# A change to a kernel

A Trainium2 kernel in Tile. Each change is traced through the code before it is run; then its result is given, and at the end why.

## The inputs

From the reference program:

~~~python
D_MODEL = 1024
BATCH = 1
SEQ = 1024
DEPTH = 1
GDN_HEADS = 4
GDN_DK = 128
GDN_DV = 128
GDN_CONV = 4
GDN_CHUNK = 64
MLSTM_HEADS = 4
MLSTM_DK = 128
MLSTM_DV = 128
MLSTM_CHUNK = 64
NSA_HEADS = 8
NSA_GROUPS = 2
NSA_HPG = NSA_HEADS // NSA_GROUPS
NSA_DH = 64
CMP_BLOCK = 32
CMP_STRIDE = 16
SEL_BLOCK = 64
SEL_TOPN = 4
WINDOW = 512
Q_BLOCK = 128
REL_BUCKETS = 32
REL_MAX_DIST = 128
N_BRANCH = 3
BRANCH_W = 512
D_FF = -(-8 * D_MODEL // (3 * 256)) * 256
PLE_DIM = 256
EPS = 1e-6
NEG = -1e30
FORCE_SCORE = 1e4
IN_SIZES = [
    GDN_HEADS * GDN_DK, GDN_HEADS * GDN_DK, GDN_HEADS * GDN_DV, GDN_HEADS * GDN_DV, GDN_HEADS, GDN_HEADS,
    MLSTM_HEADS * MLSTM_DK, MLSTM_HEADS * MLSTM_DK, MLSTM_HEADS * MLSTM_DV, MLSTM_HEADS * MLSTM_DV, MLSTM_HEADS, MLSTM_HEADS,
    NSA_HEADS * NSA_DH] + [NSA_GROUPS * NSA_DH] * 6 + [NSA_HEADS * 3, N_BRANCH * D_MODEL]
D_IN = sum(IN_SIZES)
kernel_name = "hybrid_gdn_mlstm_nsa_block"
~~~

The reference program's inputs, by name, type and shape:

~~~text
x: float32 [1, 1024, 1024]
p: float32 [1, 1, 1024, 256]
rel_bias: float32 [32, 8]
norm_mix: float32 [1, 1024]
w_in: float32 [1, 1024, 8488]
conv_w: float32 [1, 4, 1536]
gdn_a_log: float32 [1, 4]
gdn_dt_bias: float32 [1, 4]
gdn_norm: float32 [1, 128]
mlstm_b_i: float32 [1, 4]
mlstm_b_f: float32 [1, 4]
mlstm_norm: float32 [1, 128]
nsa_q_norm: float32 [1, 64]
nsa_k_norm: float32 [1, 3, 64]
nsa_cmp_pe: float32 [1, 2, 32, 64]
nsa_w_cmp: float32 [1, 2, 32, 64, 64]
w_branch: float32 [1, 3, 512, 1024]
w_out: float32 [1, 1024, 1024]
norm_ffn: float32 [1, 1024]
w_ffn_in: float32 [1, 1024, 5632]
w_ffn_out: float32 [1, 2816, 1024]
norm_ple: float32 [1, 1024]
w_ple_gate: float32 [1, 1024, 1024]
w_ple_proj: float32 [1, 256, 1024]
~~~

## The kernel

This version passes the check below. Parts that the changes do not touch are left out, as marked.

~~~python
import math
from contextlib import ExitStack
import numpy as np
import concourse.bass as bass
import concourse.tile as tile
from concourse import mybir
from concourse._compat import with_exitstack
from concourse.ap import AP
F32 = mybir.dt.float32
F32R = mybir.dt.float32r
I32 = mybir.dt.int32
AF = mybir.ActivationFunctionType
OP = mybir.AluOpType
AX = mybir.AxisListType
P = 128
S = 1024
D = 1024
NT = S // P
KC = D // P
DFF = 2816
NFP = DFF // 256
W_BUFS = 4, 5
NORM_LAG = 6.0
A_BUFS = {"u": 8, "x": 6, "c": 10}
B_BUFS = 10
L_BUFS = 71
ATT_RATE = 3.8
ATT_POOL = ()
MG_ATT = 10
U_AT = 9
X_PARTS = 2
COMBINE_LAG = 8.0
GATES_AHEAD = 4
X_AHEAD = 4
EPS = 1e-6
NEG = -1e30
BIG = 1e9
_CONST_COLS = {}
_SETUP_COLS = {}
def _bucket(dist):
    d = np.maximum(dist, 0)
    df = np.maximum(d, 1).astype(np.float64)
    large = 16 + np.floor(np.log(df / 16) / math.log(8.0) * 16 + 1e-9 * (d > 16)).astype(np.int64)
    large = np.minimum(large, 31)
    return np.where(d < 16, d, large)
def _constants():
    f = np.float32
    cols, early = [], []
    def add(name, a, setup=False):
        a = np.asarray(a, f).reshape(P, -1)
        to, at = (early, _SETUP_COLS) if setup else (cols, _CONST_COLS)
        at[name] = (sum(c.shape[1] for c in to), a.shape[1])
        to.append(a)
    m = np.arange(P)
    add("ident", np.eye(P))
    add("flip", np.eye(P)[::-1], True)
    same = (m[:, None] // 64) == (m[None] // 64)
    add("blk", same)
    add("tri", same & (m[:, None] <= m[None]), True)
    sel = np.zeros((P, 4, P))
    sel[:64, 0] = 1
    sel[64:, 1] = 1
    sel[63, 2] = 1
    sel[127, 3] = 1
    add("sel", sel, True)
    j = m[:, None] % 64
    i = np.arange(64)[None]
    add("stacki", j == i)
    add("cmask", np.where(i >= j, 0.0, NEG))
    def lev(r, c, s):
        return (r // (2 * s) == c // (2 * s)) & ((r // s) % 2 == 0) & ((c // s) % 2 == 1)
# ... lines 72 to 76 left out
    add("far", far)
    t = np.arange(S).reshape(NT, P).T
    cur = t // 64
    jj = np.arange(16)[None, None]
# ... lines 81 to 86 left out
    def onehot(dist, shift):
        b = _bucket(dist)
        o = np.zeros((33, dist.size), f)
        o[b.ravel(), np.arange(dist.size)] += 1.0
        if shift:
            o[31] -= 1.0
        neg = dist.ravel() < 0
        o[:32, neg] = 0.0
        o[32] = np.where(neg, NEG, 0.0)
        return o
    y = np.arange(384)
    near = onehot(255 - y, True)
    b, q = np.meshgrid(np.arange(16), np.arange(128), indexing="ij")
    cmp_ = onehot(992 - (16 * q + b), False)
    return np.concatenate(cols, 1), np.concatenate(early, 1), np.concatenate([near, cmp_], 1)
_C128, _CSET, _C33 = _constants()
def _rows(w):
    return w.reshape(-1, P, w.shape[1]).transpose(1, 0, 2)
_MG = ([0, 1, 2], [3, 4, 5], [6, 7], [8, 9], [10, 11])
def _blocks(w_in, w_branch, w_out, w_ffn_in, w_ffn_out, w_ple_gate, w_ple_proj):
    out = []
    def cols(w, *cs):
        out.append(np.concatenate([_rows(w[:, c:c + n]) for c, n in cs], 2).reshape(P, -1))
    out.append(w_ple_proj.reshape(2, P, D).transpose(1, 0, 2).reshape(P, -1))
    rows = np.zeros((D, 256), w_in.dtype)
    for dst, src, n in ((0, 2048, 4), (4, 4108, 4), (8, 2052, 4), (12, 4104, 4), (16, 5392, 24)):
        rows[:, dst:dst + n] = w_in[:, src:src + n]
    cols(rows, (0, 256))
    def gates(b):
        cols(w_in, (5416 + 256 * b, 256))
    for h in range(4):
        c = 128 * h
        cols(w_in, (c, 128), (512 + c, 128))
# ... lines 120 to 128 left out
    for b in _MG[4]:
        gates(b)
    wc = w_branch[2].reshape(2, 4, 64, D).transpose(1, 0, 2, 3).reshape(512, D)
    for w in (w_branch[0], w_branch[1], wc):
        cols(w, (0, 512))
# ... lines 134 to 157 left out
    chan = [a[n].reshape(8, P).T for n in ("norm_mix", "norm_ffn", "norm_ple")]
# ... lines 159 to 175 left out
_CH = {"mix": (0, 8), "ffn": (8, 8), "ple": (16, 8), "conv": (24, 48), "gdn": (72, 1), "mls": (73, 1),
       "pe": (74, 64), "rowb": (138, 1)}
def bc(ap, shape):
    return ap.to_broadcast(list(shape))
_HALF = range(0, 4), range(4, 8)
class Trunk:
    def __init__(self, ctx, tc, x, p, w, relb, chan, rowp, wcmp, c128, cset, c33, out, dbg=None):
        self.tc, self.nc, self.ctx = tc, tc.nc, ctx
        self.x, self.p, self.w, self.relb, self.chan_d, self.rowp_d = x, p, w, relb, chan, rowp
        self.wcmp, self.c128_d, self.cset_d, self.c33_d, self.out = wcmp, c128, cset, c33, out
        self.dbg = dbg or {}
        self.sides = []
        self.u2 = {}
        self.pe_time, self.lagging = 0.0, []
        self.flags = set()
        self.nblk, self.keys, self.credit = 0, {}, 0.0
    def mm(self, out, lhsT, rhs, start=True, stop=True):
        self.nc.tensor.matmul(out, lhsT, rhs, start=start, stop=stop)
    def tr(self, out, in_):
        n = in_.shape[0]
        self.nc.tensor.transpose(out, in_, self.ident[:n, :n])
    def a4(self, name, dt=F32, tag="c"):
        return self.apool.tile([P, 1032], dt, tag=tag, name=name, bufs=A_BUFS[tag])
    def b2(self, name, dt=F32):
        return self.bpool.tile([P, 512], dt, tag="b", name=name, bufs=B_BUFS)
    def s2(self, name):
        return self.stage.tile([P, 512], F32, tag="s", name=name)
    def l2(self, name, dt=F32, pool=None):
        return (pool or self.late).tile([P, 512], dt, tag="l", name=name)
    def ahead(self, names, depth, load):
        queue, got = list(names), {}
        def get(name):
            while queue and (name not in got or len(got) <= depth):
                n = queue.pop(0)
                got[n] = load(n)
            return got.pop(name)
        return get
    def small(self, name, shape, dt=F32, bufs=None):
        return self.spool.tile(list(shape), dt, tag=name, name=name, **({"bufs": bufs} if bufs else {}))
    def ps(self, name, tag="sd"):
        return self.psum.tile([P, 512], F32, tag=tag, name=name, bufs=self.psbufs[tag])
    def dump(self, name, ap, col=None):
        if name in self.dbg:
            d = self.dbg[name]
            self.nc.sync.dma_start(d if col is None else d[col], ap)
    def rsqrt(self, x, tag, y=None):
        nc = self.nc
        shp = list(x.shape)
        y = y if y is not None else self.small("rsq_y" + tag, shp)
        t = self.small("rsq_t" + tag, shp)
        nc.vector.tensor_scalar(y.bitcast(I32), x.bitcast(I32), -0.5, 1597463007.0, OP.mult, OP.add)
        for _ in range(3):
            nc.vector.tensor_tensor(t, y, y, OP.mult)
            nc.vector.scalar_tensor_tensor(t, t, -0.5, x, OP.mult, OP.mult)
            nc.vector.scalar_tensor_tensor(y, t, 1.5, y, OP.add, OP.mult)
        return y
    def rsqrt_col(self, x, tag):
        nc = self.nc
        y = self.small("rsq_y" + tag, [P, 1], bufs=2)
        t = self.small("rsq_t" + tag, [P, 1], bufs=2)
        nc.vector.tensor_scalar(y.bitcast(I32), x.bitcast(I32), -0.5, 1597463007.0, OP.mult, OP.add)
        c = 1.0
        for _ in range(3):
            nc.vector.scalar_tensor_tensor(t, y, x, y, OP.mult, OP.mult)
            nc.vector.scalar_tensor_tensor(y, t, -3.0 / (c * c), y, OP.add, OP.mult)
            c = -0.5 * c ** 3
        return y, c
    def split(self, hi, lo, src, scale=None):
        nc = self.nc
        if scale is None:
            nc.scalar.activation(hi, src, AF.Copy)
            nc.vector.tensor_tensor(lo, src, hi.bitcast(F32), OP.subtract)
        else:
            nc.scalar.activation(hi, src, AF.Copy, scale=scale)
            nc.vector.scalar_tensor_tensor(lo, src, scale, hi.bitcast(F32), OP.mult, OP.subtract)
    def later(self, lag, fn):
        self.lagging.append((self.pe_time + lag, fn))
    def passed(self, us):
        self.pe_time += us
        while self.lagging and self.lagging[0][0] <= self.pe_time:
            self.lagging.pop(0)[1]()
    def advance(self, n):
        self.credit += n
        n = int(self.credit)
        self.credit -= n
        while n > 0 and self.sides:
            moved = False
            for g in list(self.sides):
                try:
                    r = next(g)
                except StopIteration:
                    self.sides.remove(g)
                    moved = True
                    continue
                if r != "wait":
                    moved = True
                    n -= 1
                    if n <= 0:
                        break
            if not moved:
                return
    def drain_sides(self):
        while self.sides:
            before = len(self.sides)
            moved = False
            for g in list(self.sides):
                try:
                    if next(g) != "wait":
                        moved = True
                except StopIteration:
                    self.sides.remove(g)
                    moved = True
            assert moved, "sides wait for each other"
    def need(self, *flags):
        while not all(f in self.flags for f in flags):
            yield "wait"
    def run_blocks(self, blocks, rate, both=0, first=None):
        nc = self.nc
        n = len(blocks)
        where = []
        for _, key, *_ in blocks:
            if key is None or key not in self.keys:
                self.keys[key] = self.nblk
                self.nblk += 1
            where.append(self.nblk - 1 if key is None else self.keys[key])
        def load(i):
            if i < n:
                self.raw[i] = []
                for q in range(4):
                    t = self.wpool.tile([P, 512], F32, tag="wraw", name="wraw", bufs=W_BUFS[0])
                    nc.sync.dma_start(t, self.w[where[i], :, q * 512:q * 512 + 512])
                    self.raw[i].append(t)
        def halve(i):
            if i < n:
                parts = self.raw.pop(i)
                if len(blocks[i]) > 2:
                    parts = blocks[i][2](parts)
                self.wsplit[i] = []
                for t in parts:
                    hi = self.wpool.tile([P, 512], F32R, tag="whi", name="whi", bufs=W_BUFS[1])
                    lo = self.wpool.tile([P, 512], F32R, tag="wlo", name="wlo", bufs=W_BUFS[1])
                    nc.scalar.activation(hi, t, AF.Copy)
                    eng = nc.vector if len(blocks[i]) == 2 and len(self.wsplit[i]) % 2 < both else nc.gpsimd
                    eng.tensor_tensor(lo, t, hi.bitcast(F32), OP.subtract)
                    self.wsplit[i].append((hi, lo))
        self.raw, self.wsplit = {}, {}
        load(0)
        if first:
            first()
            with self.tc.issue_after(self.squared):
                halve(0)
        else:
            halve(0)
        load(1)
        for i, (fn, *_) in enumerate(blocks):
            halve(i + 1)
            load(i + 2)
            for _ in fn(self.wsplit.pop(i)):
                self.advance(rate)
    @staticmethod
    def wcols(wb, kcs, kc, cs):
        o = kc * (2048 // kcs) + cs.start
        return tuple(t[:, o % 512:o % 512 + cs.stop - cs.start] for t in wb[o // 512])
    def chan_block(self, u, evac, ncols=2, kcs=KC, hfs=(0, 1), halves_first=False):
        def gen(wb):
            order = [(ct, hf) for ct in range(ncols) for hf in hfs]
            if halves_first:
                order = [(ct, hf) for hf in hfs for ct in range(ncols)]
            for ct, hf in order:
                cs = slice(ct * P, ct * P + P)
                ps = self.ps("mm", "mm")
                for kc in range(kcs):
                    uh, ul = u(kc, hf)
                    wh, wl = self.wcols(wb, kcs, kc, cs)
                    self.mm(ps, wh, uh, kc == 0, False)
                    self.mm(ps, wh, ul, False, False)
                    self.mm(ps, wl, uh, False, kc == kcs - 1)
                    if kc % 2 == 1 and kc < kcs - 1:
                        yield
                evac(ct, hf, ps)
                self.passed(kcs * 0.64)
                yield
        return gen
    def tok_block(self, u, evac, kcs=KC, nsplit=1, tts=range(NT)):
        def gen(wb):
            n = 2048 // kcs // nsplit
            for tt in tts:
                for s in range(nsplit):
                    ps = self.ps("mm", "mm")
                    cs = slice(s * n, s * n + n)
                    for kc in range(kcs):
                        uh, ul = u(kc, tt)
                        wh, wl = self.wcols(wb, kcs, kc, cs)
                        self.mm(ps[:, :n], uh, wh, kc == 0, False)
                        self.mm(ps[:, :n], uh, wl, False, False)
                        self.mm(ps[:, :n], ul, wh, False, kc == kcs - 1)
                        if kc == 3 and kcs > 4:
                            yield
                    evac(tt, s, ps)
                    self.passed(kcs * n / 800)
                    yield
        return gen
    def norm_rows(self, src, tt, xn, tag):
        nc = self.nc
        sq = self.small("nr_ssq" + tag, [P, 1], bufs=3)
        self.squared = nc.scalar.activation(xn, src, AF.Square, scale=D ** -0.5, accum_out=sq).ins
        nc.vector.tensor_scalar(sq, sq, EPS, None, OP.add)
        r, c = self.rsqrt_col(sq, "nr" + tag)
        nc.vector.tensor_scalar(xn, src, r, c, OP.mult, OP.mult)
    def to_channels(self, xns, hf, gain, name, tag="sd"):
        res = []
        for kc in range(KC):
            ps = self.ps("trx", tag)
            for q in range(4):
                self.tr(ps[:, q * P:q * P + P], xns[q][:, kc * P:kc * P + P])
            t = self.upool.tile([P, 1024], F32R, tag="u", name=name) if hf else self.a4(name, F32R, "u")
            hi, lo = t[:, 0:512], t[:, 512:1024]
            self.split(hi, lo, ps, gain[:, kc:kc + 1])
            res.append((hi, lo))
        return res
    def setup(self):
        nc = self.nc
        self.ident = self.cpool.tile([P, P], F32, name="ident")
        ch = self.cpool.tile([P, self.chan_d.shape[1]], F32, name="chan")
        self.chan = {k: ch[:, o:o + n] for k, (o, n) in _CH.items()}
        self.xts = [self.a4("xt")[:, :D] for _ in range(NT)]
        nc.scalar.dma_start(self.ident, self.c128_d[:, :P])
        for tt in range(4):
            self.fetch_x(tt)
        nc.scalar.dma_start(ch, self.chan_d)
    def fetch_x(self, tt):
        w = D // X_PARTS
        for i in range(0, D, w):
            self.nc.sync.dma_start(self.xts[tt][:, i:i + w], self.x[tt * P:tt * P + P, i:i + w])
    def setup2(self):
        nc = self.nc
        self.pts = [self.b2("pt") for _ in range(4)]
        for i in range(4):
            nc.sync.dma_start(self.pts[i][:, :].rearrange("p (t c) -> p t c", t=2),
                              self.p[256 * i:256 * i + 256].rearrange("(t p) c -> p t c", p=P))
        for tt in range(4, NT):
            self.fetch_x(tt)
        c = self.spool.tile([P, self.c128_d.shape[1] - P], F32, name="c128")
        nc.sync.dma_start(c, self.c128_d[:, P:])
        for k, (o, n) in _CONST_COLS.items():
            if k != "ident":
                setattr(self, k, c[:, o - P:o - P + n])
        self.qm = self.qm.rearrange("p (s c) -> p s c", c=64)
        c = self.a4("cset", tag="x")
        nc.sync.dma_start(c[:, :self.cset_d.shape[1]], self.cset_d)
        for k, (o, n) in _SETUP_COLS.items():
            setattr(self, k, c[:, o:o + n])
        self.selm = self.sel.rearrange("p (s c) -> p s c", c=P)
        self.uh, self.xns = {}, {}
        self.norm_x(0)
    def norm_x(self, hf):
        self.xns[hf] = []
        for tt in _HALF[hf]:
            xn = self.a4("xn", tag="x")[:, :D]
            self.norm_rows(self.xts[tt], tt, xn, "x")
            self.xns[hf].append(xn)
    def split_u(self, hf):
        self.uh[hf] = self.to_channels(self.xns.pop(hf), hf, self.chan["mix"], "u")
    def load_gains(self):
        nc = self.nc
        rp = self.b2("rowp")
        nc.sync.dma_start(rp[:, :260], bc(self.rowp_d, [P, 260]))
        coef = self.coef = self.small("coef", [P, 8])
        nc.scalar.activation(coef[:, 0:4], rp[:, 0:4], AF.Exp)
        nc.vector.tensor_scalar(coef[:, 0:4], coef[:, 0:4], -1.0, None, OP.mult)
        nc.vector.memset(coef[:, 4:8], -1.0)
        gk = self.gk = self.small("gk", [P, 3, 64])
        nc.vector.tensor_tensor(gk, rp[:, 68:260].rearrange("p (i d) -> p i d", d=64),
                                bc(rp[:, 4:68].unsqueeze(1), [P, 3, 64]), OP.mult)
        nc.vector.tensor_scalar(gk, gk, 0.125, None, OP.mult)
    def u(self, kc, hf):
        hi, lo = self.uh[hf][kc]
        return hi, lo
    def utok(self, kc, tt):
        hi, lo = self.uh[tt // 4][kc]
        s = slice((tt % 4) * P, (tt % 4) * P + P)
        return hi[:, s], lo[:, s]
    def gates_block(self):
        nc = self.nc
        rows = self.a4("gaterows", tag="x")
        bias = self.small("rowbias", [P, 1])
        def evac(ct, hf, ps):
            if hf == 0:
                self.tc.keep_in_program_order(
                    nc.vector.tensor_tensor(bias, self.chan["rowb"], self.rowscale, OP.mult))
            nc.scalar.activation(rows[:40, hf * 512:hf * 512 + 512], ps[:40], AF.Identity,
                                 bias=bias[:40], scale=self.rowscale[:40])
            if hf == 1:
                self.flags.add("rows")
        self.gaterows = rows
        return self.chan_block(self.u, evac, ncols=1)
    def gates_side(self):
        nc = self.nc
        sm = self.small
        yield from self.need("rows")
        ps = self.ps("gtr")
        for tt in range(NT):
# ... lines 478 to 485 left out
        nc.scalar.activation(az, az, AF.Exp, scale=-1.0)
# ... lines 487 to 502 left out
        ps = self.ps("gcum")
# ... lines 504 to 524 left out
        ps = self.ps("mtr")
# ... lines 526 to 533 left out
        ps = self.ps("mtr2")
# ... lines 535 to 538 left out
        ps = self.ps("msel")
# ... lines 540 to 574 left out
        nc.scalar.activation(emt, mt, AF.Exp, scale=-1.0)
# ... lines 576 to 584 left out
    def row_bcast(self, col, name):
        nc = self.nc
        d = self.b2(name + "_d")
        d3 = d[:, :].rearrange("p (t c) -> p t c", c=64)
        nc.gpsimd.tensor_tensor(d3, bc(self.stacki.unsqueeze(1), [P, NT, 64]),
                                bc(col.unsqueeze(2), [P, NT, 64]), OP.mult)
        ps = self.ps(name)
        self.mm(ps, self.blk, d)
        return ps
    def gdn_blocks(self, h):
        nc = self.nc
        st = self.gd[h] = {}
        def evac(which):
            def f(ct, hf, ps):
                n = which[ct]
                sl = slice(hf * 512, hf * 512 + 512)
                if n == "z":
                    if hf == 0:
                        st["z"] = self.a4("zs", tag="x")
                    nc.scalar.activation(st["z"][:, sl], ps, AF.Tanh, scale=0.5)
                    nc.vector.scalar_tensor_tensor(st["z"][:, sl], st["z"][:, sl], 1.0, ps, OP.add, OP.mult)
                else:
                    if hf == 0:
                        st[n] = self.a4("x" + n, tag="x")
                        nc.gpsimd.memset(st[n][:, 0:3], 0.0)
                    nc.scalar.activation(st[n][:, 3 + hf * 512:3 + hf * 512 + 512], ps, AF.Copy)
                if hf == 1:
                    self.flags.add(("g", h, n))
            return f
        return [(self.chan_block(self.u, evac("qk")), None), (self.chan_block(self.u, evac("vz")), None)]
    def conv_silu(self, xs, tap, name):
        nc = self.nc
        w = self.chan["conv"].rearrange("p (t k) -> p t k", k=4)[:, tap]
        y = self.a4(name)[:, :S]
        nc.vector.tensor_scalar(y, xs[:, 3:3 + S], w[:, 3:4], None, OP.mult)
        for k in range(3):
            nc.vector.scalar_tensor_tensor(y, xs[:, k:k + S], w[:, k:k + 1], y, OP.mult, OP.add)
        t = self.a4("ct")[:, :S]
        nc.scalar.activation(t, y, AF.Tanh, scale=0.5)
        nc.vector.scalar_tensor_tensor(y, t, 1.0, y, OP.add, OP.mult)
        return y
    def four_tr(self, src, name, tag="sd"):
        ps = self.ps(name, tag)
        for q in range(4):
            self.tr(ps[:, q * P:q * P + P], src[:, q * P:q * P + P])
        return ps
    def gdn_solve(self, h):
# ... lines 632 to 634 left out
        H = range(2)
# ... lines 636 to 643 left out
        for w, src in enumerate((kT, qT)):
# ... lines 645 to 660 left out
        for hf in H:
# ... lines 662 to 676 left out
        for hf in H:
# ... lines 678 to 682 left out
        for hf in H:
# ... lines 684 to 699 left out
        V, W = r3(self.b2("gV")), r3(self.b2("gW"))
        ps = self.ps("lev1")
# ... lines 702 to 704 left out
        for hf in H:
# ... lines 706 to 711 left out
        for e in range(1, 6):
# ... lines 713 to 715 left out
            Q = r3(self.b2("gQ"))
# ... lines 717 to 721 left out
            if e < 5:
# ... lines 723 to 727 left out
                W = W2
            V2 = r3(self.b2("gV"))
            nc.vector.tensor_tensor(V2, V, r3(ps), OP.add)
            V = V2
# ... lines 732 to 743 left out
        for hf in H:
# ... lines 745 to 747 left out
        st.update(V=V, za=za, wT=wT, vt=vt, kd=kd, qT=qT)
        self.flags.add(("gs", h))
    def gdn_scan(self, h):
# ... lines 751 to 753 left out
        H = range(2)
# ... lines 755 to 763 left out
        for tt in range(NT):
# ... lines 765 to 787 left out
        s2 = self.small("g_s2", [P, NT])
# ... lines 789 to 795 left out
        for hf in H:
# ... lines 797 to 800 left out
        for hf in H:
# ... lines 802 to 809 left out
    def mls_blocks(self, h):
        nc = self.nc
        st = self.ml[h] = {}
        def evac(which):
            def f(ct, hf, ps):
                n = which[ct]
                sl = slice(hf * 512, hf * 512 + 512)
                if hf == 0:
                    st[n] = self.a4("m" + n, tag="x")
                if n == "o":
                    nc.scalar.activation(st[n][:, sl], ps, AF.Tanh, scale=0.5)
                else:
                    nc.scalar.activation(st[n][:, sl], ps, AF.Copy, scale=128 ** -0.5 if n == "k" else 1.0)
                if hf == 1:
                    self.flags.add(("m", h, n))
            return f
        return [(self.chan_block(self.u, evac("qk")), None), (self.chan_block(self.u, evac("vo")), None)]
    def mls_side(self, h):
        nc = self.nc
        st = self.ml[h]
        H = range(2)
# ... lines 831 to 837 left out
        E = self.b2("mE")
# ... lines 839 to 842 left out
        ps = self.ps("mqk")
# ... lines 844 to 850 left out
        for hf in H:
# ... lines 852 to 857 left out
        for hf in H:
# ... lines 859 to 861 left out
        C = self.small("mC", [P, 129], bufs=2)
        nc.gpsimd.memset(C, 0.0)
        num = self.a4("mnum")[:, :].rearrange("p (t c) -> p t c", c=129)
        for tt in range(NT):
            ops = self.ps("mops")
            for e in range(2):
# ... lines 868 to 871 left out
                if c < 15:
# ... lines 873 to 876 left out
                    C = C2
# ... lines 878 to 886 left out
        sq = self.a4("m_sq")
# ... lines 888 to 898 left out
        for hf in H:
# ... lines 900 to 903 left out
        for hf in H:
# ... lines 905 to 916 left out
        def q_evac(g):
            def f(tt, s, ps):
                t = self.s2("nq")
                nc.vector.tensor_copy(t[:, :256], ps[:, :256])
                nc.sync.dma_start(self.nq[tt, :, 256 * g:256 * g + 256], t[:, :256])
                sq = t[:, 256:]
                nc.scalar.activation(sq, ps[:, :256], AF.Square)
                nc.vector.tensor_reduce(st["qss"][:, tt, 4 * g:4 * g + 4], sq.rearrange("p (h d) -> p h d", d=64), AX.X, OP.add)
                if tt == 7:
                    self.flags.add(("nq", g))
            return f
# ... lines 928 to 931 left out
            def f(tt, s, ps):
                sl = slice(tt * P, tt * P + P)
                nc.vector.tensor_copy(st["k" + n][:, sl], ps[:, 0:P])
                nc.scalar.activation(st["v" + n][:, sl], ps[:, P:2 * P], AF.Copy)
                sq = self.b2("nksq")[:, :P]
                nc.scalar.activation(sq, ps[:, :P], AF.Square)
                nc.vector.tensor_reduce(st["kss" + n][:, tt], sq.rearrange("p (g d) -> p g d", d=64), AX.X, OP.add)
                if tt == 7:
                    self.flags.add(("nk", n))
            return f
        def c_evac(ct, hf, ps):
            n = "kv"[ct]
            if hf == 0:
                st["c" + n] = self.a4("nc" + n, tag="x")
            nc.scalar.activation(st["c" + n][:, hf * 512:hf * 512 + 512], ps, AF.Copy)
            if hf == 1:
                self.flags.add(("nc", n))
# ... lines 949 to 951 left out
    def nsa_tables(self):
# ... lines 953 to 968 left out
        scr = self.dpool.tile([8, n], F32, name="relscr")
# ... lines 970 to 999 left out
    def nsa_load_tables(self):
        nc = self.nc
        nt = [self.a4("near") for _ in range(2)]
        ct = self.a4("cmpb", tag="x")
        for i in range(2):
            nc.sync.dma_start(nt[i][:, :1024], self.tabs[:, 1024 * i:1024 * i + 1024])
        nc.sync.dma_start(ct[:, :960], self.tabs[:, 2048:3008])
        self.near = [nt[i // 2][:, (i % 2) * 512:(i % 2) * 512 + 512] for i in range(4)]
        self.cmpb = [ct[:, 480 * i:480 * i + 480] for i in range(2)]
# ... lines 1009 to 1019 left out
        for hf in range(2):
# ... lines 1021 to 1075 left out
        sq = self.b2("ncsq")[:64, :P].rearrange("p (g d) -> p g d", d=64)
# ... lines 1077 to 1084 left out
        lo = self.b2("nclo", F32R)[:64, :P].rearrange("p (g d) -> p g d", d=64)
# ... lines 1086 to 1089 left out
        ps = self.ps("nctr")
# ... lines 1091 to 1099 left out
    def nsa_side(self):
        yield from self.nsa_compress()
        yield from self.nsa_keys("s", 1)
        yield from self.nsa_keys("w", 2)
# ... lines 1104 to 1152 left out
    def att_scores(self, br, qt, hp):
# ... lines 1154 to 1178 left out
        lo = st["lo" + br]
# ... lines 1180 to 1187 left out
        for n in range(4):
# ... lines 1189 to 1194 left out
            def scores(dst, khh, klo):
                self.mm(dst, ql, khh, True, False)
                self.mm(dst, qh, klo, False, True)
# ... lines 1198 to 1212 left out
            scores(sp2[:, :nk - cut], hh[:, ks + cut:ks + nk], lo[gp, ks + cut:ks + nk])
            def far(src, a, b, i):
                if br == "w":
                    bias = self.far[:, 384 - farw:384] if qt < 4 else self.far
                    nc.vector.tensor_tensor_reduce(pt[:, a:b], src, bias, 1.0, -3e38, OP.add, OP.max,
                                                   mx[:, n, i:i + 1])
                else:
                    nb_ = (b - a) // 64
                    nc.vector.tensor_tensor_reduce(
                        pt[:, a:b].rearrange("p (b c) -> p b c", c=64), src.rearrange("p (b c) -> p b c", c=64),
                        bc(msk[:, g, a // 64:b // 64].unsqueeze(2), [P, nb_, 64]), 1.0, -3e38, OP.add, OP.max,
                        mx[:, n, i:i + 1])
# ... lines 1225 to 1331 left out
    def mg_block(self, b, half):
        nc = self.nc
        def evac(ct, hf, ps):
            t = self.s2("mg") if b < MG_ATT or half == 0 else self.l2("mg")
            nc.scalar.activation(t, ps, AF.Tanh, scale=0.5)
            i = 2 * b + ct
            nc.sync.dma_start(self.mg[i, :, hf * 512:hf * 512 + 512], t)
        return (self.chan_block(self.u, evac, hfs=(half,)), ("mg", b))
    def load_y(self, src, scale):
        nc = self.nc
        res = {}
        for kk in range(4):
            for hf in range(2):
                t = self.l2("yld")
                nc.sync.dma_start(t, src[kk, :, hf * 512:hf * 512 + 512])
                hi, lo = self.l2("yhi", F32R), self.l2("ylo", F32R)
                self.split(hi, lo, t, scale)
                res[kk, hf] = (hi, lo)
        return res
    def branch_blocks(self):
# ... lines 1352 to 1357 left out
        ys = {}
        def load(br):
            ys[br] = self.load_y((self.ya, self.yb, self.yc)[br], nrm[:, br:br + 1] if br < 2 else None)
        def load_gate(n):
            t = self.l2("mgld")
            nc.sync.dma_start(t, self.mg[n[0], :, n[1] * 512:n[1] * 512 + 512])
            return t
        gate = self.ahead([(d, hf) for d in range(24) for hf in range(2)], GATES_AHEAD, load_gate)
        def gen_for(br, half):
            def gen(wb):
                if br == 0 and half == 0:
                    self.swap()
                if half == 0 and br < 2:
                    load(br + 1)
                y = ys[br]
                def evac(ct, hf, ps):
                    d = 4 * half + ct
                    gt = gate((8 * br + d, hf))
                    if br == 0:
                        a = acc[d, hf] = self.l2("acc")
                        nc.vector.scalar_tensor_tensor(a, gt, 1.0, ps, OP.add, OP.mult)
                    else:
                        t = self.l2("brt")
                        nc.vector.scalar_tensor_tensor(t, gt, 1.0, ps, OP.add, OP.mult)
                        a = acc[d, hf]
                        (nc.vector if br == 2 else nc.gpsimd).tensor_tensor(a, a, t, OP.add)
                    if br == 2:
                        mh, ml = self.l2("mhi", F32R), self.l2("mlo", F32R)
                        nc.scalar.activation(mh, a, AF.Copy, scale=0.5)
                        nc.vector.scalar_tensor_tensor(ml, a, 0.5, mh.bitcast(F32), OP.mult, OP.subtract)
                        self.merged[d, hf] = (mh, ml)
                        del acc[d, hf]
                yield from self.chan_block(lambda kc, hf: y[kc, hf], evac, ncols=4, kcs=4)(wb)
# ... lines 1391 to 1396 left out
    def out_blocks(self):
        nc = self.nc
        self.h = {}
        def mt(kc, tt):
            hi, lo = self.merged[kc, tt // 4]
            s = slice((tt % 4) * P, (tt % 4) * P + P)
            return hi[:, s], lo[:, s]
        def load_x(n):
            c, tt = n
            t = self.l2("xt")[:, :256]
            nc.sync.dma_start(t, self.x[tt * P:tt * P + P, c * 256:c * 256 + 256])
            return t
        xs = self.ahead([(c, tt) for hf in range(2) for c in range(4) for tt in _HALF[hf]], X_AHEAD, load_x)
        def evac(c):
            def f(tt, s, ps):
                if c == 0:
                    self.h[tt] = [self.l2("h") for _ in range(2)]
                xt = xs((c, tt))
                dst = self.h[tt][c // 2][:, (c % 2) * 256:(c % 2) * 256 + 256]
                nc.vector.tensor_tensor(dst, xt, ps[:, :256], OP.add)
                if c == 3:
                    self.norm_after(tt, "ffn")
            return f
        return [(self.tok_block(mt, evac(c), tts=_HALF[hf]), ("out", c)) for hf in range(2) for c in range(4)]
    def norm_after(self, tt, which):
        nc = self.nc
        h = self.h[tt]
        sq = self.small("na_ssq", [P, 2], bufs=3)
        xn = [self.l2("xn") for _ in range(2)]
# ... lines 1426 to 1433 left out
        if which == "ffn" and tt == NT - 1:
            self.ub = {n: [None] * 4 for n in ("B11", "B21", "B22", "T1", "T2", "T3", "T4")}
            for k in range(4):
                self.later(NORM_LAG + COMBINE_LAG * k, lambda k=k: self.ffn_combine(k))
    def to_u2(self, tt, which, xn):
        nc = self.nc
        hf, q = tt // 4, tt % 4
# ... lines 1441 to 1443 left out
        gain = self.chan[which]
# ... lines 1445 to 1452 left out
    def u2c(self, kc, hf):
        return self.u2["ffn", kc, hf]
    def u2t(self, kc, tt):
        hi, lo = self.u2["ple", kc, tt // 4]
        s = slice((tt % 4) * P, (tt % 4) * P + P)
        return hi[:, s], lo[:, s]
    def ffn_combine(self, k):
        nc = self.nc
        B = lambda k, hf: self.u2["ffn", k, hf]
        self.ub["B11"][k], self.ub["B21"][k], self.ub["B22"][k] = B(k, 0), B(k + 4, 0), B(k + 4, 1)
        def part(n, t, pool=None):
            hi, lo = self.l2("ut" + n + "h", F32R, pool), self.l2("ut" + n + "l", F32R, pool)
            nc.scalar.activation(hi, t, AF.Copy)
            nc.gpsimd.tensor_tensor(lo, t, hi.bitcast(F32), OP.subtract)
            self.ub[n][k] = hi, lo
        def whole(pair):
            t = self.l2("uw")
            nc.vector.tensor_tensor(t, pair[0].bitcast(F32), pair[1].bitcast(F32), OP.add)
            return t
# ... lines 1472 to 1482 left out
    def ffn_blocks(self):
# ... lines 1484 to 1486 left out
        def put(f, hf, t):
            hi, lo = self.l2("ahi", F32R), self.l2("alo", F32R)
            nc.scalar.activation(hi, t, AF.Copy)
            nc.gpsimd.tensor_tensor(lo, t, hi.bitcast(F32), OP.subtract)
            act[f, hf] = (hi, lo)
        def gate(ct, hf, ps):
            t = act[ct, hf] = self.l2("sil")
            nc.scalar.activation(t, ps, AF.Silu)
        def up(ct, hf, ps):
            t = act[ct, hf]
            nc.vector.tensor_tensor(t, t, ps, OP.mult)
            put(ct, hf, t)
# ... lines 1499 to 1512 left out
        def seven(f):
            def gen(wb):
                def product(n, b):
                    ps = self.ps("mm", "mm")
                    w = wb[n]
                    for k in range(4):
                        wh, wl = (t[:, k * P:k * P + P] for t in w)
                        uh, ul = self.ub[b][k]
                        self.mm(ps, wh, uh, k == 0, False)
                        self.mm(ps, wh, ul, False, False)
                        self.mm(ps, wl, uh, False, k == 3)
                    self.passed(2.56)
                    return ps
                def add(x, ps, to=None):
                    t = to if to is not None else self.l2("fc")
                    nc.vector.tensor_tensor(t, x, ps, OP.add)
                    return t
                c1 = self.l2("fc")
                nc.scalar.activation(c1, product(0, "B11"), AF.Copy)
                yield
                t2 = add(c1, product(1, "T2"))
                yield
                g0 = add(c1, product(2, "B21"), c1)
                nc.scalar.activation(g0, g0, AF.Silu)
                yield
                t3 = add(t2, product(3, "T3"))
                yield
                p5 = product(4, "T1")
                add(t2, p5, t2)
                u1 = add(t3, p5)
                yield
                add(t3, product(5, "T4"), t3)
                nc.vector.tensor_tensor(t3, t3, g0, OP.mult)
                put(f, 0, t3)
                yield
                add(t2, product(6, "B22"), t2)
                nc.scalar.activation(t2, t2, AF.Silu)
                nc.vector.tensor_tensor(t2, t2, u1, OP.mult)
                put(f, 1, t2)
                yield
            return gen
        def down(i):
            def gen(wb):
                for hf in range(2):
                    for s in range(2):
                        for tt in _HALF[hf]:
                            ps = self.ps("mm", "mm")
                            c = slice((tt % 4) * P, (tt % 4) * P + P)
                            for k in range(2):
                                ah, al = (t[:, c] for t in act[2 * i + k, hf])
                                wh, wl = wb[2 * s + k]
                                self.mm(ps, ah, wh, k == 0, False)
                                self.mm(ps, ah, wl, False, False)
                                self.mm(ps, al, wh, False, k == 1)
                            nc.vector.tensor_tensor(self.h[tt][s], self.h[tt][s], ps, OP.add)
                            if i == NFP - 1 and s == 1:
                                self.norm_after(tt, "ple")
                            self.passed(1.28)
                            yield
            return gen
        for i in range(NFP):
            if i == 0:
                blocks.append((self.chan_block(self.u2c, gate, halves_first=True), None))
                blocks.append((self.chan_block(self.u2c, up, halves_first=True), None))
            else:
                blocks.append((seven(2 * i), None, sums))
                blocks.append((seven(2 * i + 1), None, sums))
            blocks.append((down(i), None))
        return blocks
    def ple_proj_block(self):
        nc = self.nc
        pT = {}
        def prep(hf):
            for k in range(2):
                pT[k, hf] = (self.b2("pThi", F32R), self.b2("pTlo", F32R))
            for tt in _HALF[hf]:
                t = self.pts[tt // 2][:, (tt % 2) * 256:(tt % 2) * 256 + 256]
                q = tt % 4
                ps = self.ps("ptr")
                for k in range(2):
                    self.tr(ps[:, k * P:k * P + P], t[:, k * P:k * P + P])
                for k in range(2):
                    hi, lo = pT[k, hf]
                    self.split(hi[:, q * P:q * P + P], lo[:, q * P:q * P + P], ps[:, k * P:k * P + P])
        def a(k, tt):
            hi, lo = pT[k, tt // 4]
            s = slice((tt % 4) * P, (tt % 4) * P + P)
            return hi[:, s], lo[:, s]
        def evac(tt, s, ps):
            t = self.s2("pp")
            nc.scalar.activation(t, ps, AF.Copy)
            nc.sync.dma_start(self.pp[tt, :, s * 512:s * 512 + 512], t)
        def gen(wb):
            prep(0)
            self.split_u(0)
            self.norm_x(1)
            prep(1)
            for n, _ in enumerate(self.tok_block(a, evac, kcs=2, nsplit=2)(wb)):
                if n == U_AT:
                    self.split_u(1)
                    self.load_gains()
                yield
        return gen
    def ple_blocks(self):
        nc = self.nc
        def load_pp(n):
            c, tt = n
            t = self.l2("sg")
            nc.sync.dma_start(t[:, 256:], self.pp[tt, :, c * 256:c * 256 + 256])
            return t
        pps = self.ahead([(c, tt) for hf in range(2) for c in range(4) for tt in _HALF[hf]], X_AHEAD, load_pp)
        def evac(c):
            def f(tt, s, ps):
                cs = slice((c % 2) * 256, (c % 2) * 256 + 256)
                pg = pps((c, tt))
                t, pp = pg[:, :256], pg[:, 256:]
                nc.scalar.activation(t, ps[:, :256], AF.Sigmoid)
                nc.vector.tensor_tensor(t, t, pp, OP.mult)
                h = self.h[tt][c // 2][:, cs]
                nc.gpsimd.tensor_tensor(t, t, h, OP.add)
                nc.sync.dma_start(self.out[tt * P:tt * P + P, c * 256:c * 256 + 256], t)
            return f
        return [(self.tok_block(self.u2t, evac(c), tts=_HALF[hf]), ("ple", c)) for hf in range(2) for c in range(4)]
    def build(self, stages="ABCNRF"):
        nc, tc = self.nc, self.tc
        self.gd, self.ml, self.ns = {}, {}, {}
        self.cpool = self.ctx.enter_context(tc.tile_pool(name="const", bufs=1))
        self.dpool = self.ctx.enter_context(tc.tile_pool(name="scratch", bufs=1, space=bass.MemoryType.DRAM))
        self.wpool = self.ctx.enter_context(tc.tile_pool(name="weights", bufs=1))
        right = ExitStack()
        self.upool = right.enter_context(tc.tile_pool(name="u1", bufs=KC, side="right"))
        def swap():
            right.close()
            self.late2 = self.ctx.enter_context(tc.tile_pool(name="late2", bufs=2 * KC, side="right"))
        self.swap = swap
        dt = self.dpool
        self.ya = dt.tile([4, P, S], F32, name="ya")
        self.yb = dt.tile([4, P, S], F32, name="yb")
        self.pp = dt.tile([NT, P, D], F32, name="pps")
        self.yc = dt.tile([4, P, S], F32, name="yc")
        self.nq = dt.tile([NT, P, 512], F32, name="nqs")
        self.tabs = dt.tile([P, 3008], F32, name="tabs")
        self.mg = dt.tile([24, P, S], F32, name="mgs")
        MS = bass.MemoryType.PSUM
        with tc.tile_pool(name="small", bufs=1) as self.spool, tc.tile_pool(name="mix", bufs=1) as self.apool, \
                tc.tile_pool(name="halves", bufs=1) as self.bpool, tc.tile_pool(name="stage", bufs=2) as self.stage:
            self.setup()
            with tc.tile_pool(name="ps1", bufs=1, space=MS) as self.psum:
# ... lines 1661 to 1669 left out
                def side():
                    yield from self.gates_side()
                    yield from self.nsa_tables()
                    for h in range(4):
                        yield from self.gdn_solve(h)
                    for h in range(4):
                        yield from self.mls_side(h)
                    yield from self.nsa_side()
                def scans():
                    for h in range(4):
                        yield from self.gdn_scan(h)
# ... lines 1681 to 1683 left out
            with tc.tile_pool(name="ps2", bufs=1, space=MS) as self.psum:
# ... lines 1685 to 1688 left out
        with tc.tile_pool(name="small2", bufs=1) as self.spool, tc.tile_pool(name="late", bufs=L_BUFS) as self.late, \
                tc.tile_pool(name="ps3", bufs=1, space=MS) as self.psum:
# ... lines 1691 to 1693 left out
def tile_trunk(ctx, tc, *args, **kw):
    Trunk(ctx, tc, *args, **kw).build()
def kernel(**inputs):
# ... lines 1697 to 1701 left out
    for k, a in arrays.items():
        args[k[3:-5]] = nc.dram_tensor(k, a.shape, mybir.dt.from_np(a.dtype), kind="ExternalInput").ap()
    args["out"] = nc.dram_tensor("out_0_dram", (S, D), F32, kind="ExternalOutput").ap()
# ... lines 1705 to 1709 left out
~~~

## The check

Each version is built for the chip and then run in the instruction-level simulator with its race detector on. The run must end, and the outputs must be finite and agree with the reference within bounds. A version can fail by a data race, a semaphore race, a deadlock, NaN or inf, wrong values, a read of memory that it has not written, or a refusal by the build. The simulator fills memory that was never written with NaN and refuses most reads of bytes that still belong to an earlier tile. Tile gives a tile its slot at its first write; tiles of one tag take their slots in the order in which the code first writes them, while other ready work may be reordered; a deadlock over slots is found when the kernel is built.

## Change 1, to the kernel above

~~~diff
--- before.py
+++ after.py
@@ -1,5 +1,5 @@
 import math
-from contextlib import ExitStack
+from contextlib import ExitStack, contextmanager
 import numpy as np
 import concourse.bass as bass
 import concourse.tile as tile
@@ -28,7 +28,8 @@
 ATT_POOL = ()
 MG_ATT = 10
 U_AT = 9
-X_PARTS = 2
+X_PARTS = 1
+XN_POOL = ()
 COMBINE_LAG = 8.0
 GATES_AHEAD = 4
 X_AHEAD = 4
@@ -286,6 +287,17 @@
                     self.sides.remove(g)
                     moved = True
             assert moved, "sides wait for each other"
+    @contextmanager
+    def in_order(self):
+        emitted = self.nc.cur_bb.bb.instructions
+        n = len(emitted)
+        yield
+        last = {}
+        for i in list(emitted[n:]):
+            if i.engine in last:
+                self.tc.add_manual_dep(i, last[i.engine], mybir.DependencyInfo(
+                    mybir.DependencyClass.NoSync, mybir.DependencyReason.DATA), reason="in_order")
+            last[i.engine] = i.name
     def need(self, *flags):
         while not all(f in self.flags for f in flags):
             yield "wait"
@@ -319,19 +331,25 @@
                     eng.tensor_tensor(lo, t, hi.bitcast(F32), OP.subtract)
                     self.wsplit[i].append((hi, lo))
         self.raw, self.wsplit = {}, {}
+        def following(i):
+            halve(i + 1)
+            load(i + 2)
         load(0)
         if first:
+            self.starting = self.in_order()
+            self.starting.__enter__()
             first()
-            with self.tc.issue_after(self.squared):
-                halve(0)
-        else:
-            halve(0)
+        halve(0)
         load(1)
         for i, (fn, *_) in enumerate(blocks):
-            halve(i + 1)
-            load(i + 2)
+            if first and i == 0:
+                self.following = lambda: following(0)
+            else:
+                following(i)
             for _ in fn(self.wsplit.pop(i)):
                 self.advance(rate)
+            if first and i == 0:
+                self.starting.__exit__(None, None, None)
     @staticmethod
     def wcols(wb, kcs, kc, cs):
         o = kc * (2048 // kcs) + cs.start
@@ -356,7 +374,7 @@
                 self.passed(kcs * 0.64)
                 yield
         return gen
-    def tok_block(self, u, evac, kcs=KC, nsplit=1, tts=range(NT)):
+    def tok_block(self, u, evac, kcs=KC, nsplit=1, tts=range(NT), pair=False):
         def gen(wb):
             n = 2048 // kcs // nsplit
             for tt in tts:
@@ -373,26 +391,18 @@
                             yield
                     evac(tt, s, ps)
                     self.passed(kcs * n / 800)
-                    yield
+                    if s or not pair:
+                        yield
         return gen
-    def norm_rows(self, src, tt, xn, tag):
-        nc = self.nc
-        sq = self.small("nr_ssq" + tag, [P, 1], bufs=3)
-        self.squared = nc.scalar.activation(xn, src, AF.Square, scale=D ** -0.5, accum_out=sq).ins
-        nc.vector.tensor_scalar(sq, sq, EPS, None, OP.add)
-        r, c = self.rsqrt_col(sq, "nr" + tag)
-        nc.vector.tensor_scalar(xn, src, r, c, OP.mult, OP.mult)
-    def to_channels(self, xns, hf, gain, name, tag="sd"):
-        res = []
-        for kc in range(KC):
-            ps = self.ps("trx", tag)
-            for q in range(4):
-                self.tr(ps[:, q * P:q * P + P], xns[q][:, kc * P:kc * P + P])
-            t = self.upool.tile([P, 1024], F32R, tag="u", name=name) if hf else self.a4(name, F32R, "u")
-            hi, lo = t[:, 0:512], t[:, 512:1024]
-            self.split(hi, lo, ps, gain[:, kc:kc + 1])
-            res.append((hi, lo))
-        return res
+    def to_channels(self, xns, kc, gain):
+        hf = len(self.uh) - 1
+        ps = self.ps("trx")
+        for q in range(4):
+            self.tr(ps[:, q * P:q * P + P], xns[q][:, kc * P:kc * P + P])
+        t = self.upool.tile([P, 1024], F32R, tag="u", name="u") if hf else self.a4("u", F32R, "u")
+        hi, lo = t[:, 0:512], t[:, 512:1024]
+        self.split(hi, lo, ps, gain[:, kc:kc + 1])
+        self.uh[hf].append((hi, lo))
     def setup(self):
         nc = self.nc
         self.ident = self.cpool.tile([P, P], F32, name="ident")
@@ -426,16 +436,20 @@
         for k, (o, n) in _SETUP_COLS.items():
             setattr(self, k, c[:, o:o + n])
         self.selm = self.sel.rearrange("p (s c) -> p s c", c=P)
-        self.uh, self.xns = {}, {}
-        self.norm_x(0)
-    def norm_x(self, hf):
-        self.xns[hf] = []
-        for tt in _HALF[hf]:
-            xn = self.a4("xn", tag="x")[:, :D]
-            self.norm_rows(self.xts[tt], tt, xn, "x")
-            self.xns[hf].append(xn)
-    def split_u(self, hf):
-        self.uh[hf] = self.to_channels(self.xns.pop(hf), hf, self.chan["mix"], "u")
+        self.uh = {}
+        self.junk = self.a4("xsq", tag="x")[:, :D]
+        for i in range(2):
+            self.norm_x(i)
+    def norm_x(self, i):
+        nc = self.nc
+        sq = self.small("nr_ssqx", [P, 2], bufs=2)
+        for j in range(2):
+            nc.scalar.activation(self.junk, self.xts[2 * i + j], AF.Square, scale=D ** -0.5, accum_out=sq[:, j:j + 1])
+        nc.vector.tensor_scalar(sq, sq, EPS, None, OP.add)
+        r = self.rsqrt(sq, "nr")
+        for j in range(2):
+            eng = nc.gpsimd if (i, j) in XN_POOL else nc.vector
+            eng.tensor_scalar(self.xts[2 * i + j], self.xts[2 * i + j], r[:, j:j + 1], None, OP.mult)
     def load_gains(self):
         nc = self.nc
         rp = self.b2("rowp")
@@ -1604,14 +1618,19 @@
             nc.sync.dma_start(self.pp[tt, :, s * 512:s * 512 + 512], t)
         def gen(wb):
             prep(0)
-            self.split_u(0)
-            self.norm_x(1)
-            prep(1)
-            for n, _ in enumerate(self.tok_block(a, evac, kcs=2, nsplit=2)(wb)):
-                if n == U_AT:
-                    self.split_u(1)
-                    self.load_gains()
+            for tt, _ in enumerate(self.tok_block(a, evac, kcs=2, nsplit=2, pair=True)(wb)):
+                if tt % 4 == 0:
+                    self.uh[tt // 4] = []
+                for kc in range(2 * (tt % 4), 2 * (tt % 4) + 2):
+                    self.to_channels(self.xts[4 * (tt // 4):4 * (tt // 4) + 4], kc, self.chan["mix"])
+                if tt in (0, 1):
+                    self.norm_x(tt + 2)
+                if tt == 2:
+                    prep(1)
+                if tt == 3:
+                    self.following()
                 yield
+            self.load_gains()
         return gen
     def ple_blocks(self):
         nc = self.nc
~~~

### Trace

1. Hunks in order.
- Import: adds `contextmanager`.
- Constants: `X_PARTS` 2→1, so one 128x1024 DMA per x tile; `XN_POOL = ()`.
- `in_order`: collects the instructions emitted inside it and adds, per engine, a NoSync edge from each to its predecessor.
- `run_blocks`: the start runs inside `in_order`; `issue_after(self.squared)` goes; for block 0 `halve(1)`/`load(2)` move into `self.following`. Tags `wraw` (4 slots), `whi`/`wlo` (5 each).
- `tok_block`: `pair` yields once per `tt`.
- `norm_rows` removed; `to_channels` handles one `kc`, PSUM tag `sd`, slots `u`.
- `setup2`/`norm_x`: squares into one `junk` tile (tag `x`), statistics [P,2], x scaled in place in `xts` (tag `c`).
- `ple_proj_block.gen`: interleaves `to_channels`, `norm_x(2)`, `norm_x(3)`, `prep(1)`, `following`; `load_gains` comes last.

2. `X_PARTS = 1`. `w = 1024`, one trip, `self.xts[tt][:, 0:1024]`. All columns are written before the square reads them. Closed.

3. `norm_x`. Is each operand written first? `accum_out=sq[:, j:j + 1]` for j=0,1 fills both columns before `sq + EPS`. `rsqrt(sq, "nr")` seeds y from the bits, then three times t=y², t=-0.5·t·x, y=(t+1.5)·y: an ordinary Newton step with no residual factor, so dropping the factor `c` is right. The scaled tile is `xts[2i+j]` by `r[:, j:j+1]`, a [P,1] scalar from SBUF, legal on VectorE. `XN_POOL` is empty, so GpSimd never takes it. `junk` is rewritten by ACT only and never read. The tags `rsq_ynr` and `rsq_tnr` have one slot; the readers of one call precede the next call's first write in the code. Closed.

4. In-place x. Does a later reader need raw x? `out_blocks.load_x` reads `self.x` in DRAM, not `xts`. Closed as far as printed lines show.

5. Index run for `to_channels`. With `pair=True`, kcs=2 and nsplit=2, the generator yields 8 times. tt=0: `uh[0]=[]`, hf=0, kc 0,1 from `xts[0:4]`, scaled by `norm_x(0)` and `norm_x(1)`. tt=3: kc 6,7. tt=4: `uh[1]=[]`, hf=1, `xts[4:8]`, scaled by `norm_x(2)` at tt=0 and `norm_x(3)` at tt=1. tt=7: kc 6,7. All 16 entries land in order before block 1. `prep(1)` at tt=2 precedes the tt=4 matmuls that read `pT[k, 1]`. Closed.

6. Tag `b`, 10 slots: `pts` 4 + `pT` of half 0, 4 = 8. `prep(1)` adds 4, needing two releases: `pts[0]` and `pts[1]`, last read in `prep(0)`. Those reads are earlier in the code, so in-order issue can serve them. Closed.

7. `in_order` scope. It is entered before `first()` and exited after the block 0 loop, so it spans `first`, `halve(0)`, `load(1)`, all eight `tt` trips and `following`. `last[i.engine]` chains every instruction of an engine in code order. The edge direction matches that of `issue_after`, which draws from the later instruction to the earlier. Reordering of ready work on an engine is therefore excluded in this span. Does any instruction then need a later one on its own engine?

8. `wraw`: `load(1)` needs the four slots that `halve(0)` reads, earlier in the code. `load(2)` needs the slots `halve(1)` reads, also earlier. By itself harmless.

9. `whi` with 5 slots. `halve(0)` takes four: tiles 0 to 3. Which are used until when? `wcols` with kcs=2: `o = kc*1024 + s*512`, so `wb` index 0 (kc0,s0), 1 (kc0,s1), 2 (kc1,s0), 3 (kc1,s1). Every `tt` reads all four; tile 0 is last read by the matmuls of tt=7, s=0.

10. At tt=3 `self.following()` emits `halve(1)`. Its first `nc.scalar.activation(hi, t, AF.Copy)` takes slot 5. Its second needs a sixth `whi` tile, so it needs a block-0 tile released. The earliest release, tile 0, comes after the tt=7, s=0 matmuls. Could block 1 have fewer tiles? `cols(rows, (0, 256))` gives 8·256 = 2048 columns, and `load` always forms four 512-column tiles, so four `hi` are written when no parts function is given; `gates_block` is an ordinary `chan_block`.

11. Can PE reach tt=7, s=0 while ACT is held at that second `hi`? The code after tt=3 on ACT contains `nc.scalar.activation(t, ps, AF.Copy)` in the `pp` evac, and `split`'s `nc.scalar.activation(hi, src, AF.Copy, scale=scale)` in `to_channels`. Both are chained after `halve(1)`. PE order after tt=3 is: mm tiles (4,0),(4,1), two trx tiles, (5,0),(5,1), two trx, (6,0),(6,1), two trx, (7,0). That is 13 PSUM tiles of one bank each, each with an ACT reader that cannot run.

12. How many banks could hold them? `psbufs` is in the left-out part of `build`, but the Trainium skill's PSUM page gives 8 banks of 2 KiB per partition, and each `ps` is 512 fp32, one bank. Before (7,0) there are 12 unreleased tiles, more than 8 under any split between `mm` and `sd`. PE stalls before tt=7.

13. The cycle is then: ACT `hi` number 2 of `halve(1)` waits for a `whi` slot; the slot waits for PE at tt=7; PE waits for a PSUM slot; the slot waits for an ACT evacuation that the chain puts behind that `hi`. Earlier, `halve(1)` was equally early in the code, but ACT evacuations could go ahead of its waiting copies. The new edges remove exactly that freedom.

14. Remaining places. The `wlo` writes on GpSimd have the same slot limit. `load_gains` comes after everything and meets no new hazard. The sides wait on `rows`, written in block 1. `to_u2` and `norm_after` are left out, so whether they call the removed helpers is not visible.

15. Forecast: the five `whi` slots against a strict ACT order form a wait cycle that does not depend on timing, and Tile finds a slot deadlock while building. It is met before any value is computed. The residual doubt is whether the captured instruction list really yields the edges.

Verdict before the run: it deadlocks (chance of passing: 7 in 100).

### Result

The version deadlocked.

~~~text
DeadlockException: Deadlock detected!
Tile n_mx_9554 (needed by I-9555, InstMemset from kernel.py::1181) is waiting for a slot of tag 'n_mx' (without tag= or offset=, a tile's tag is its name) of pool 'small' (bufs=3); all of that tag's slots are held by n_mx_9290, n_mx_9352, n_mx_9473.
Tile n_acc_9647 (needed by I-9648, InstMemset from kernel.py::1276) is waiting for a slot of tag 'n_acc' (without tag= or offset=, a tile's tag is its name) of pool 'small' (bufs=1); all of that tag's slots are held by n_acc_9430.
Tile whi_446 (needed by I-448, InstActivation from kernel.py::329) is waiting for a slot of tag 'whi' (without tag= or offset=, a tile's tag is its name) of pool 'weights' (bufs=5); all of that tag's slots are held by whi_174, whi_178, whi_182, whi_186, whi_442.
Tile wraw_460 (needed by I-461, InstDMACopy from kernel.py::318) is waiting for a slot of tag 'wraw' (without tag= or offset=, a tile's tag is its name) of pool 'weights' (bufs=4); all of that tag's slots are held by wraw_192, wraw_194, wraw_196, wraw_458.
Tile mm_502 (needed by I-503, InstMatmult from kernel.py::194) is waiting for a slot of tag 'mm' (without tag= or offset=, a tile's tag is its name) of pool 'ps1' (bufs=2); all of that tag's slots are held by mm_466, mm_476.
If the tiles on a line above must be live at the same time, raise bufs= for their tag or give some of them another tag.
  line 1724, in kernel: with tile.TileContext(nc) as tc:
~~~

## Trying a fix

Steps 9 to 13 hold. `whi_446` is the second copy of `halve(1)`; `whi_174` to `whi_186` are block 0's, `whi_442` is the first copy. `mm_502` is tile (5,0), behind `mm_466` and `mm_476`. `wraw_460` belongs to `load(2)`. The `n_mx` and `n_acc` lines are likely consequences.

~~~diff
--- before.py
+++ after.py
@@ -1628,5 +1628,5 @@
                 if tt == 2:
                     prep(1)
-                if tt == 3:
+                if tt == NT - 1:
                     self.following()
                 yield
~~~

At `tt == 7` every block 0 matmul and evacuation precedes `halve(1)` in the code, so the `whi` and `wlo` slots that block 0 holds are released by earlier instructions, and `load(2)` likewise follows the readers of `wraw`. No buffer grows. Tag `b` still reaches ten slots, with `pts[0]` and `pts[1]` already read. What remains is a fault behind the first one, in left-out lines such as the side work or a removed helper's callers. Chance of passing: 86 in 100.

The patched version passed the check.

The run confirms that the build finds no slot deadlock and that the outputs agree; the patched version was not run on a chip. The patch cures the fault: each release that `halve(1)` waits for now depends only on instructions emitted before it. In each of the tags `whi` and `wlo`, block 0 holds four of the five slots; the fifth is free and waits for no release. It gives up the interleaving of `halve(1)` and `load(2)` with `tt` 4 to 7 of block 0, and keeps the rest of the change.

## Why change 1 failed

The rule comes from the code and the message: under the NoSync edges to `last[i.engine]`, a slot wait is safe only if the release depends on nothing that the same chain places behind the waiting instruction. Before the change no such edges existed in block 0, so ACT evacuations could overtake the waiting weight copies.

On a chip. The build stops while the instructions are being ordered, so no program exists and nothing reaches a chip.

The trace in hindsight. The forecast was right. Steps 9 to 13 decided it: six `whi` tiles wanted against five slots, under one ACT order.

Step 13 is false in "equally early in the code": the passing kernel emitted `halve(1)` before the generator of block 0, the failing one after `tt` 3. The sentence "Steps 9 to 13 hold" above is too broad by that clause; the wait cycle in step 13 stands.

Step 12 left `psbufs` open and argued from 8 banks; the message gives `mm` 2 slots, so PE stops at `tt` 5, sooner than that bound required. The bound held.

The deadlock settles step 15's doubt that the edges are really drawn. The patched version passes, so the removed helpers that step 14 asked about are not missed, and the `n_mx` and `n_acc` lines were no separate fault.

To carry over. When a change chains each engine's instructions in code order, check every slot wait inside the chain: the instruction that releases the slot must not depend on anything the same chain places after the waiting one. Here that means counting the slots of the prefetched weight tiles against the last reader of the current block.
